# A change to a kernel

A Trainium2 kernel in raw Bass. Each change is traced through the code before it is run; then its result is given, and at the end why.

## The inputs

From the reference program:

~~~python
D_MODEL = 1024
BATCH = 1
SEQ = 512
DEPTH = 4
DEC_BATCH = 8
DEC_SEQ = 1
PAST_LEN = 256
PAGE_SIZE = 128
N_MIXERS = 3
POOL_WINDOWS = (2, 4, 8, 16)
N_POOL_GROUPS = len(POOL_WINDOWS)
POOL_GROUP = D_MODEL // N_POOL_GROUPS
POOL_HIST = max(POOL_WINDOWS) - 1
CONV_WIDTH = 31
CONV_HIST = CONV_WIDTH - 1
N_HEADS = 8
HEAD_DIM = D_MODEL // N_HEADS
QK_DIM = HEAD_DIM // 2
D_FF = -(-8 * D_MODEL // (3 * 256)) * 256
QBLOCK = 128
NORM_EPS = 1e-6
MASK_VALUE = -1e30
N_POOL_LAYERS = len(range(0, DEPTH, N_MIXERS))
N_CONV_LAYERS = len(range(1, DEPTH, N_MIXERS))
N_ATTN_LAYERS = len(range(2, DEPTH, N_MIXERS))
kernel_name = "pool_conv_diffattn_hybrid_step"
~~~

The reference program's inputs, by name, type and shape:

~~~text
x_prompt: float32 [1, 512, 1024]
x_sample: float32 [8, 1, 1024]
state_pool: float32 [2, 8, 15, 1024]
state_conv: float32 [1, 8, 30, 1024]
cache_k: float32 [1, 20, 128, 8, 2, 64]
cache_v: float32 [1, 20, 128, 8, 128]
page_table: int32 [8, 2]
norm_mix: float32 [4, 1024]
norm_ffn: float32 [4, 1024]
pool_w: float32 [2, 4, 256, 256]
pool_scale: float32 [2, 1024]
conv_w_in: float32 [1, 1024, 2048]
conv_b_in: float32 [1, 2048]
conv_dw: float32 [1, 31, 1024]
conv_dw_b: float32 [1, 1024]
conv_ln_g: float32 [1, 1024]
conv_ln_b: float32 [1, 1024]
conv_w_out: float32 [1, 1024, 1024]
conv_b_out: float32 [1, 1024]
attn_w_qkv: float32 [1, 1024, 3072]
attn_q_norm: float32 [1, 64]
attn_k_norm: float32 [1, 64]
attn_lq1: float32 [1, 64]
attn_lk1: float32 [1, 64]
attn_lq2: float32 [1, 64]
attn_lk2: float32 [1, 64]
attn_subln: float32 [1, 128]
attn_w_o: float32 [1, 1024, 1024]
ffn_w_gate: float32 [4, 1024, 2816]
ffn_w_up: float32 [4, 1024, 2816]
ffn_w_down: float32 [4, 2816, 1024]
~~~

## The kernel

This version passes the check below. Parts that the changes do not touch are left out, as marked.

~~~python
import math
from contextlib import ExitStack
import numpy as np
import concourse.bass as bass
from concourse import mybir
F32 = mybir.dt.float32
F32R = mybir.dt.float32r
I32 = mybir.dt.int32
ALU = mybir.AluOpType
ACT = mybir.ActivationFunctionType
AX = mybir.AxisListType
P = 128
D = 1024
KT = D // P
SEQ, DEC = 512, 8
T = SEQ + DEC
HALF = T // 2
# ... lines 18 to 22 left out
HIST_P, HIST_C, TAPS = 15, 30, 31
# ... lines 24 to 100 left out
DVE_TILES, POOL_TILES, PE_TILES = (1, 3), (0, 2), (4, 5, 6, 7)
SHIFTS, ROUNDS = 4, 8
ZW = SEQ + SHIFTS * (ROUNDS - 1)
TAPS_IN_LOOP = (0, 4, 10, 17, 23, 30, 46, 62)
PRODUCTS_IN_LOOP = (4, 12, 20, 28, 36, 44, 56, 62)
BY_SP = 8
# ... lines 107 to 135 left out
def trunk_step(nc, x_prompt, x_sample, state_pool, state_conv, cache_k, cache_v, page_table,
# ... lines 137 to 143 left out
    with ctx:
# ... lines 145 to 165 left out
        sq = fixed("sq", [P, 2, T])
# ... lines 167 to 171 left out
        avg = fixed("avg", [P, P])
# ... lines 173 to 254 left out
        conv = take("conv", [P, KT, T])
# ... lines 256 to 270 left out
        def shift(j, f):
            s, c = divmod(f, 4)
            n = ZW if s < SHIFTS - 1 else ZW - SHIFTS
            return glu_z[j % 2][32 * s:32 * s + 32, c, 0:n], glu[32 * c:32 * c + 32, PE_TILES[j], s:s + n]
# ... lines 275 to 330 left out
        acc = nc.alloc_psum_tensor("acc", [P, 4, 512], F32)
# ... lines 332 to 335 left out
        def sem(name):
            return ctx.enter_context(nc.semaphore(name))
# ... lines 338 to 355 left out
        ready0 = sem("ready0")
        stored, moved, last_stored = sem("stored"), sem("moved"), sem("last_stored")
        act_seq, dve_seq, pool_seq = sem("act_seq"), sem("dve_seq"), sem("pool_seq")
        mix_hi_ok, mix_lo_ok = sem("mix_hi_ok"), sem("mix_lo_ok")
# ... lines 360 to 368 stand in the diff
        nsq_ready, nrm_ready, nrm_ln, nrm_exp = sem("nsq_ready"), sem("nrm_ready"), sem("nrm_ln"), sem("nrm_exp")
        qkn_ready, t_ready, t_taken = sem("qkn_ready"), sem("t_ready"), sem("t_taken")
        qk_ready, s_taken, max_ready, exp_done, a_ready, at_ready, at_taken, pv_done = (
            sem(n) for n in ("qk_ready", "s_taken", "max_ready", "exp_done", "a_ready", "at_ready", "at_taken", "pv_done"))
# ... lines 373 to 390 left out
        XS = ((xn0, xn0_hi, xn0_lo, slice(0, 4)), (xn0, xn0_hi, xn0_lo, slice(4, 8)), (xt, xt_hi, xt_lo, 1),
# ... lines 392 to 400 left out
        def block_bank(J, b):
            return (pair[:, J % 2, 0:HALF], bank6[:, 0:HALF], None, acc[:, 2, 0:HALF], None, acc[:, 3, 0:HALF], None)[b if b % 2 else 0]
# ... lines 403 to 410 left out
        def smp_bank(q):
            return acc[:, 1, :] if q else bank7[:]
        def halves(t):
            return t.rearrange("p (h c) -> p h c", h=2)
        def sample_taps(k):
            return vec[:, V_DW:V_DW + TAPS * KT].rearrange("p (w k) -> p k w", k=KT)[:, k].unsqueeze(2)\
                .to_broadcast([P, KT // 2, DEC, TAPS])
        def sample_bias(k):
            return vec[:, V_DWB + k.start:V_DWB + k.stop].unsqueeze(2).to_broadcast([P, KT // 2, DEC])
        TP = {"start": 0, "conv": 12, "pool1": 18, "end": 34}
        @block.sync
        def _(sp):
            def into_raw(slot, src, cols):
                sp.dma_start(raw[:, slot, 0:cols].rearrange("p (k c) -> p k c", c=src.shape[-1]), src).then_inc(landed[slot], 16)
            def load(n, src, cols=1024):
                if n.start >= 4:
                    sp.wait_ge(split_lo, n.start - 3)
                into_raw(raw_of(n).slot(4), src, cols)
# ... lines 429 to 433 left out
            def load_ffn(layer):
                base = UNIT[f"ffn{layer}"]
                base_load = raw_of(At(base)).start
                def gate_up(g, f):
                    return tiles((ffn_w_gate, ffn_w_up)[g][layer], 0, KT, slice(f * P, (f + 1) * P))
                def down_tile(half, d):
                    k0, k1 = ((0, 6), (6, FH))[d % 2]
                    return tiles(ffn_w_down[layer], FH * half + k0, FH * half + k1, slice(d // 2 * P, (d // 2 + 1) * P))
# ... lines 442 to 462 left out
            for rows in (slice(0, DEC), slice(96, P)):
# ... lines 464 to 468 left out
            load_ffn(0)
            def shifted(j):
                i = PE_TILES[j]
# ... lines 472 to 478 stand in the diff
            for i in range(KT):
                for half in range(2):
                    table[i][half] = sp.value_load(page_table[i:i + 1, half:half + 1], min_val=0, max_val=cache_k.shape[1] - 1)
                    load(At(UNIT["conv_in"] + 2 * i + half), tiles(conv_w_in[0], 0, KT, slice(half * D + i * P, half * D + (i + 1) * P)))
# ... lines 483 to 488 left out
                    for s in range(SHIFTS):
                        for c in range(4):
                            sp.dma_start(taps_z[32 * s:32 * s + 32, c], taps_t[32 * c:32 * c + 32, s]).then_inc(taps_in, 16)
# ... lines 492 to 499 stand in the diff
                    sp.dma_start(dst[:, j, :], cache[0, bass.ds(table[b][j], 1)].rearrange("o p h d -> p (o h d)")).then_inc(landed_sem, 16)
            ck = cache_k.rearrange("l n p h c d -> l n p h (c d)")
            for h in range(HEADS):
                for j in range(3):
                    load(At(UNIT["qkv"] + 3 * h + j), tiles(attn_w_qkv[0], 0, KT, slice(j * D + h * P, j * D + (h + 1) * P)))
# ... lines 505 to 509 left out
            for i in range(4):
                load(At(UNIT["w_o"] + i), tiles(attn_w_o[0], 0, KT, slice(i * P, (i + 1) * P)))
# ... lines 512 to 528 left out
            for i in range(4, KT):
                load(At(UNIT["w_o"] + i), tiles(attn_w_o[0], 0, KT, slice(i * P, (i + 1) * P)))
# ... lines 531 to 546 left out
        def _(pe):
            def half_products(m, h, w_tile, s, k_hi, k_lo, start, stop):
                b = 2 * m.slot(2) + h
                for t, (w, v) in enumerate(((w_hi[s], k_hi), (w_hi[s], k_lo), (w_lo[s], k_hi))):
                    last = pe.matmul(acc[:, b, 0:HALF], w[:, w_tile * P:(w_tile + 1) * P],
                                     v[:, h * HALF:(h + 1) * HALF],
# ... lines 553 to 558 left out
            def unit(n, m, hi, lo, k0=0, k1=KT, kn_=KT, before=None):
                pe.wait_ge(split_lo, (n + 1).v)
                if k0 == 0 and (m.i is not None or m.start >= 2):
                    pe.wait_ge(evacuated, (m + -1).v)
                for k in range(k0, k1):
                    if before is not None:
# ... lines 565 to 567 left out
            def means(r):
                pe.wait_ge(sq_added, 8 * r)
                pe.wait_ge(rstd_ready, r)
                for h in range(2):
                    last = pe.matmul(pair[:, h, 0:HALF], avg[:], sqacc[:, h * HALF:(h + 1) * HALF], start=True, stop=True)
# ... lines 573 to 581 left out
            def batch(b, parts, dst=None):
                if b >= 2:
                    pe.wait_ge(tp_taken, b - 1)
                to = bank[b % 2]
# ... lines 586 to 589 left out
            def token_means():
# ... lines 591 to 594 left out
                pe.matmul(pair[0:DEC, 1, 8:10], sqacc[:, SEQ:T], avg[:, 0:2], start=True, stop=True).then_inc(mean_ready, 1)
# ... lines 596 to 602 left out
            def pool(q):
                u, m0, mix = UNIT[f"pool{q}"], TILE[f"pool{q}"], MIX[f"pool{q}"]
                x_tok = POOL_IN[q][0]
                def bands(m):
# ... lines 607 to 612 left out
                    cols = slice(m * P, (m + 1) * P)
# ... lines 614 to 620 left out
                def samples():
                    pe.matmul(smp_bank(q)[:, 0:DEC], avg[0:DEC, :], smp_diag[:], start=True, stop=True).then_inc(smp_full, 1)
# ... lines 623 to 692 left out
            def start_tile(n, k, to, taken):
                if taken:
                    pe.wait_ge(tp_taken, taken)
                for b in range(4):
                    pe.wait_ge(rows_in[b], 16)
                    last = pe.transpose(to[:, b * P:(b + 1) * P], x_rows[:, b, k * P:(k + 1) * P], ident)
# ... lines 699 to 705 left out
            def ffn(layer):
# ... lines 707 to 710 left out
                def block(J, b):
# ... lines 712 to 715 left out
                    for k in range(4):
                        cols = slice(k * P, (k + 1) * P)
                        for t, (w, v) in enumerate(((hi, x_hi), (hi, x_lo), (lo, x_hi))):
                            last = pe.matmul(block_bank(J, b), w[:, cols], v[:, k, :], start=k + t == 0 and b in (0, 1, 3, 5),
# ... lines 720 to 762 left out
            def turn_tile(layer, m0, m):
# ... lines 764 to 766 left out
                for b in range(4):
                    last = pe.transpose(bank6[:, b * P:(b + 1) * P], src[:, b * P:(b + 1) * P], ident)
                last.then_inc(tp_full, 1)
                pe.wait_ge(tp_taken, tb)
# ... lines 771 to 779 stand in the diff
                        last = pe.matmul(to[32 * c:32 * c + 32, :], diag_z[j % 3][0:rows, r, c, :],
                                         glu_z[j % 2][0:rows, c, SHIFTS * r:SHIFTS * r + SEQ], start=r == 0, stop=r == ROUNDS - 1)
                last.then_inc(tile_stacked, 1)
            def conv_mixer():
                u, m0 = UNIT["conv_in"], TILE["conv_in"]
                for i in range(KT):
                    for half in range(2):
# ... lines 787 to 791 left out
                        if n == 12:
                            pe.wait_ge(tp_taken, TP["conv"] + 4)
# ... lines 794 to 796 left out
                    if i in (1, 2):
                        pe.wait_ge(hist_in, 48)
                        for b in range(2 * i - 2, 2 * i):
                            batch(TP["conv"] + b, [(240 * k + 120 * t, chist_rows[:, t, (2 * b + k) * P:(2 * b + k + 1) * P])
                                                   for k in range(2) for t in range(2)])
                pe.wait_ge(conv_dve_ready, 1)
                stacked(2, pair[:, 0, :])
                pe.wait_ge(glu_ready, KT)
# ... lines 805 to 836 stand in the diff
                    for h in range(2):
                        last = pe.matmul(pair[:, h, 0:HALF], avg[:], glu[:, k, h * HALF:(h + 1) * HALF],
                                         start=k == 0, stop=k == KT - 1)
                last.then_inc(cvar, 1)
# ... lines 841 to 844 left out
                for k in range(KT + 2):
                    for i, t in ((0, k), (1, k - 2)):
                        if 0 <= t < KT:
                            if i == 0:
                                pe.wait_ge(mix_hi_ok, MIX["conv"] + t + 1)
                                for w in (w_hi, w_lo):
                                    for h in range(2):
                                        pe.matmul(acc[:, h, 0:HALF], w[0][:, t * P:(t + 1) * P], mix_hi[:, t, h * HALF:(h + 1) * HALF],
                                                  start=t == 0 and w is w_hi, stop=False)
                                pe.wait_ge(mix_lo_ok, MIX["conv"] + t + 1)
                                for h in range(2):
                                    last = pe.matmul(acc[:, h, 0:HALF], w_hi[0][:, t * P:(t + 1) * P],
                                                     mix_lo[:, t, h * HALF:(h + 1) * HALF], start=False, stop=t == KT - 1)
# ... lines 858 to 863 left out
            def attention():
                u, m0 = UNIT["qkv"], TILE["qkv"]
                pe.wait_ge(consts_in, 16)
                def stats(i):
# ... lines 868 to 875 left out
                    for t in range(2):
                        last = pe.matmul(pair[:, t, 0:HALF], blk, sq[:, 0, t * HALF:(t + 1) * HALF], start=True, stop=True)
# ... lines 878 to 959 left out
                pe.wait_ge(tp_taken, TP["conv"] + 6)
# ... lines 961 to 975 left out
                for h in range(HEADS + 2):
                    def mid():
# ... lines 978 to 989 left out
                    def mid():
# ... lines 991 to 1005 left out
                    def mid():
# ... lines 1007 to 1089 left out
        def _(act):
# ... lines 1091 to 1095 left out
            def split(n, cols=1024):
                q = raw_of(n)
                act.wait_ge(landed[q.slot(4)], (q.turn(4).v + 1) * 16)
                if n.start >= 2:
                    act.wait_ge(units_done, (n + -1).v)
                act.activation(w_hi[n.slot(2)][:, 0:cols], raw[:, q.slot(4), 0:cols], ACT.Copy).then_inc(split_hi, 1)
            def squares(r, m, c):
                if r > 1 or m.start >= 2:
                    act.wait_ge(sq_added, m.v + (8 * r - 9))
                act.activation(sq[:, c % 2, :], tile_of(x, m), ACT.Square).then_inc(sq_ready, 1)
# ... lines 1106 to 1200 left out
            def ffn(layer):
# ... lines 1202 to 1228 left out
                def copy_begun(J, b):
# ... lines 1230 to 1234 left out
                    act.activation(begun[b // 2][:], pair[:, J % 2, 0:HALF], ACT.Copy).then_inc(begun_ok, 1)
# ... lines 1236 to 1265 left out
                def join(j, ahead, last):
                    J, f = PAIRS * layer + j, PLAIN + j
                    for b in range(7):
                        if b == 6:
# ... lines 1270 to 1272 left out
                            act.activation(silu2[:, HALF:T], silu2[:, HALF:T], ACT.Silu).then_inc(sg_ready, 1)
# ... lines 1274 to 1290 left out
                def down_first():
                    for c in range(KT):
                        n = At(u + DOWN[0] + 2 * c)
                        if c + 1 < KT:
                            split(n + 2, 768)
                            split(n + 3, 640)
# ... lines 1297 to 1306 left out
                def down(i):
                    for c in range(4):
                        n, m = at(u + DOWN[1] + 2 * c, 8, i), at(c, 4, i)
                        last = i != 0 and c == 3 if layer >= 2 else False
                        if n.i is not None or n.start + 2 < UNITS:
                            split(n + 2, 1024 if layer < 2 and c == 3 or last else 768)
# ... lines 1313 to 1316 left out
                        if n.i is not None or n.start + 3 < UNITS:
                            split(n + 3, 1024 if layer < 2 and c == 3 or last else 640)
                        if layer < 2 or layer == 2 and m.start < KT - 1:
                            updated(r + 1, m0 + DOWN_M[1], m, c, gain)
                for half in range(2):
                    for j in PAIRS_OF[half]:
                        last = j == PAIRS_OF[half][-1]
                        def ahead(b):
                            if not last:
                                high(j + 1, b)
                            elif b in (4, 6):
                                split(At(u + DOWN[half] + b // 2 - 2), (768, 640)[b // 2 - 2])
# ... lines 1329 to 1341 left out
            def take_turned(layer, m):
                tb = TP["pool1" if layer == 2 else "end"] + 2 * m
                cols = slice(m * P, (m + 1) * P)
                if layer == 2:
                    take_batch(tb, x_turned[:, :, cols], bank6[:, :].rearrange("p (b c) -> p b c", b=4))
                    take_batch(tb + 1, xs_l[:, cols], bank7[0:DEC, 0:P])
# ... lines 1348 to 1350 left out
            def conv_mixer():
# ... lines 1352 to 1355 left out
                def products(f0, f1):
                    for f in range(f0, min(f1, TAPS * len(POOL_TILES))):
                        t, w = divmod(f, TAPS)
                        i = POOL_TILES[t]
                        if w == 0:
                            act.wait_ge(glu_ready, i + 1)
                            act.activation(conv[:, i, 0:SEQ], glu[:, i, 0:SEQ], ACT.Identity, scale=tap(0, i),
                                           bias=vec[:, V_DWB + i:V_DWB + i + 1]).then_inc(prod_ready, 1)
                        else:
                            p = (TAPS - 1) * t + w - 1
                            if p >= 3:
                                act.wait_ge(prod_added, p - 2)
                            act.activation(prod_p[:, p % 3, :], glu[:, i, w:w + SEQ], ACT.Copy, scale=tap(w, i)).then_inc(prod_ready, 1)
                def take_sum(j, summed):
                    k = PE_TILES[j]
# ... lines 1371 to 1382 stand in the diff
                        take_sum(1, bank7)
                    act.wait_ge(evacuated, m0 + 2 * i + 2)
                    if i >= 2:
                        act.wait_ge(glu_ready, i - 1)
                    act.activation(gate_s[:, i % 2, :], act_in[:, 1, :], ACT.Sigmoid,
                                   bias=vec[:, V_BIN + KT + i:V_BIN + KT + i + 1]).then_inc(gate_ready, 1)
                    if i in (1, 2):
# ... lines 1390 to 1401 stand in the diff
                take_sum(2, pair[:, 0, :])
                take_sum(3, acc[:, 2, :])
                for k in range(KT):
                    act.wait_ge(cent, k + 1)
                    act.activation(glu[:, k, 0:T], conv[:, k, :], ACT.Square).then_inc(csq, 1)
                act.wait_ge(cvar, 1)
                step(act.activation(halves(lnb[:]), pair[:, :, 0:HALF], ACT.Ln, bias=eps[:]))
                act.activation(sq[:, 0, :], lnb[:], ACT.Exp, scale=-0.5).then_inc(crstd, 1)
                for k in range(KT):
                    act.wait_ge(cnorm, k + 1)
                    act.activation(conv[:, k, :], glu[:, k, 0:T], ACT.Silu, scale=vec[:, V_LNG + k:V_LNG + k + 1],
                                   bias=vec[:, V_LNB + k:V_LNB + k + 1]).then_inc(cact, 1)
                    act.wait_ge(cact, k + 1)
                    act.activation(mix_hi[:, k, :], conv[:, k, :], ACT.Copy).then_inc(mix_hi_ok, 1)
                for i in range(KT):
                    split(At(UNIT["conv_out"] + i + 2))
                    updated(3, TILE["conv_out"], At(i), i, V_FFN + 8)
            def attention():
                u, m0 = UNIT["qkv"], TILE["qkv"]
                token_scale(4)
                def norm(i, dst):
                    act.wait_ge(nrm_ready, i + 1)
                    act.activation(halves(dst[:]), pair[:, :, 0:HALF], ACT.Ln, bias=eps[:]).then_inc(nrm_ln, 1)
                    act.wait_ge(nrm_ln, i + 1)
                    act.activation(dst[:], dst[:], ACT.Exp, scale=-0.5).then_inc(nrm_exp, 1)
                def square(i, src, m):
# ... lines 1428 to 1430 left out
                    act.activation(sq[:, 0, :], src[:], ACT.Square).then_inc(nsq_ready, 1)
# ... lines 1432 to 1445 left out
                def take_keys(i):
                    for n in range(3 * i, min(3 * i + 2, KEY_BANKS)):
                        act.wait_ge(keys_turned, n + 1)
                        b, p = divmod(n, 4)
                        act.activation(k_place[b][:, :, 2 * p * P:2 * (p + 1) * P], acc[:, n % 4, :].rearrange("p (j c) -> p j c", j=2),
                                       ACT.Copy).then_inc(keys_act, 1)
                def take_head(h):
# ... lines 1453 to 1455 left out
                    act.activation(mix_hi[:, h, 0:SEQ], acc[:, TURN_BANK[h], :], ACT.Copy, scale=sub_gain[:]).then_inc(mix_hi_ok, 1)
                for h in range(HEADS + 2):
                    n = At(u + 3 * h)
                    g = h - 1
                    if h < HEADS:
                        split(n + 2)
                    if 1 <= h <= HEADS:
# ... lines 1463 to 1465 left out
                        for j, to in enumerate((k_tok, v_tok)):
                            act.activation(to[:, g % 2], pair[:, j, :].rearrange("p (b c) -> p b c", b=4), ACT.Copy).then_inc(t_taken, 1)
# ... lines 1468 to 1558 left out
        def _(dve):
# ... lines 1560 to 1564 left out
            def split(n, cols=1024):
                dve.wait_ge(split_hi, (n + 1).v)
                if n.start >= 2:
                    dve.wait_ge(units_done, (n + -1).v)
                dve.tensor_tensor(w_lo[n.slot(2)][:, 0:cols], raw[:, raw_of(n).slot(4), 0:cols],
                                  w_hi[n.slot(2)][:, 0:cols].bitcast(F32), ALU.subtract).then_inc(split_lo, 1)
# ... lines 1571 to 1578 left out
            def pool(q):
# ... lines 1580 to 1586 left out
                def update(m):
# ... lines 1588 to 1594 left out
                    dve.scalar_tensor_tensor(halves(x[:, m, :]), accumulator(At(m0 + m)), vec[:, s:s + 1], halves(x[:, m, :]),
                                             ALU.mult, ALU.add).then_inc(evacuated, 1)
# ... lines 1597 to 1608 left out
                if q == 0:
                    for b in range(2, 4):
                        dve.wait_ge(rows_in[b], 16)
                        dve.tensor_tensor_reduce(out=ss_junk[:, b, :], in0=x_rows[:, b, :], in1=x_rows[:, b, :], scale=1.0, scalar=0.0,
                                                 op0=ALU.mult, op1=ALU.add, accum_out=tok[:, SS + b:SS + b + 1]).then_inc(ss_ready, 1)
# ... lines 1614 to 1684 left out
            def ffn(layer):
# ... lines 1686 to 1691 left out
                def scaled(k):
                    g = vec[:, V_FFN + 8 * layer + k:V_FFN + 8 * layer + k + 1]
                    for h, to in enumerate((xn0, xn1)):
                        cols = slice(h * HALF, (h + 1) * HALF)
# ... lines 1696 to 1703 left out
                def w_sum_2(j):
# ... lines 1705 to 1710 left out
                    dve.tensor_tensor(w_sum[:, 0, :], up[:, 0:512], up[:, 512:1024], ALU.add).then_inc(w_summed, 1)
# ... lines 1712 to 1727 left out
                for c in range(PLAIN):
# ... lines 1729 to 1747 left out
                    if c == 1:
                        dve.wait_ge(x_scaled, layer + 1)
                        dve.wait_ge(stored, 16 * STORED[("pool0", "conv", "attn", "pool1")[layer]])
                        for to, a, b, made in ((xt[:, 0], xn1[:, 0:4], xn0[:, 0:4], 0), (xt[:, 1], xn1[:, 4:8], xt[:, 0], 1),
# ... lines 1752 to 1754 left out
                            dve.tensor_tensor(to, a, b, ALU.subtract).then_inc(x_summed, 1)
# ... lines 1756 to 1779 left out
                def join(j, ahead, last):
                    J, f = PAIRS * layer + j, PLAIN + j
                    gate_0, only_t1, gate_1 = (block_bank(J, b) for b in (1, 3, 5))
                    for b in range(7):
                        dve.wait_ge(blk_done, 7 * J + b + 1)
                        if b == 1:
                            dve.wait_ge(begun_ok, 3 * J + 1)
                            dve.wait_ge(h_ready, FT * layer + f)
                            dve.tensor_tensor(silu2[:, 0:HALF], gate_0, begun[0][:], ALU.add).then_inc(joined, 1)
                        if b == 3:
                            dve.wait_ge(begun_ok, 3 * J + 2)
                            dve.tensor_tensor(with_t1[:], only_t1, begun[1][:], ALU.add).then_inc(joined, 1)
                        if b == 4:
                            dve.wait_ge(begun_ok, 3 * J + 3)
                            dve.tensor_tensor(up_1, only_t1, begun[2][:], ALU.add).then_inc(joined, 1)
                        if b == 5:
                            dve.wait_ge(joined, 4 * J + 2)
                            dve.tensor_tensor(silu2[:, HALF:T], gate_1, with_t1[:], ALU.add).then_inc(joined, 1)
                        if b == 6:
# ... lines 1799 to 1801 left out
                            dve.tensor_tensor(h2[:, 0:HALF], block_bank(J, 6), silu2[:, 0:HALF], ALU.mult).then_inc(h_ready, 1)
# ... lines 1803 to 1812 left out
                def down_first():
                    for c in range(KT):
# ... lines 1815 to 1824 left out
                        dve.tensor_tensor(halves(x[:, c, :]), accumulator(At(c)), halves(x[:, c, :]), ALU.add).then_inc(evacuated, 1)
                        if c + 1 < KT:
                            split(n + 3, 640)
# ... lines 1828 to 1831 left out
                def down(i):
                    for c in range(4):
                        n, m = at(u + DOWN[1] + 2 * c, 8, i), at(c, 4, i)
                        last = i != 0 and c == 3 if layer >= 2 else False
                        if n.i is not None or n.start + 2 < UNITS:
                            split(n + 2, 1024 if layer < 2 and c == 3 or last else 768)
                        dve.wait_ge(units_done, (n + 2).v)
                        out = tile_of(x, m) if layer < 3 else x_out[:, c, :]
                        dve.tensor_tensor(halves(out), accumulator(At(c)), halves(tile_of(x, m)), ALU.add)\
                           .then_inc(evacuated, 1)
                        if n.i is not None or n.start + 3 < UNITS:
                            if layer == 2 and n.i is None and m.start == KT - 1:
                                dve.wait_ge(sq_ready, 48)
                                dve.wait_ge(sq_added, 47)
                                dve.tensor_tensor(sqacc[:], sqacc[:], sq[:, 1, :], ALU.add).then_inc(sq_added, 1)
                            split(n + 3, 1024 if layer < 2 and c == 3 or last else 640)
                        if gain is not None:
                            next_low(XIN[r + 1], m, gain)
                for half in range(2):
                    for j in PAIRS_OF[half]:
                        last = j == PAIRS_OF[half][-1]
                        def ahead(b):
                            if not last:
                                low(j + 1, b)
                            elif b in (4, 6):
                                split(At(u + DOWN[half] + b // 2 - 2), (768, 640)[b // 2 - 2])
# ... lines 1858 to 1868 left out
            def conv_mixer():
# ... lines 1870 to 1874 left out
                step(dve.tensor_copy(by_shift[:, 0:ROUNDS - 1], vec[:, V_DW:V_DW + n].rearrange(
                    "p (r s i) -> p r s i", r=ROUNDS - 1, s=SHIFTS)[:, :, :, PE_TILES[0]:KT]))
                step(dve.memset(by_shift[:, ROUNDS - 1], 0.0))
                dve.tensor_copy(by_shift[:, ROUNDS - 1, 0:SHIFTS - 1], vec[:, V_DW + n:V_DW + TAPS * KT].rearrange(
                    "p (s i) -> p s i", s=SHIFTS - 1)[:, :, PE_TILES[0]:KT]).then_inc(taps_ready, 1)
                def taps(f0, f1):
                    for f in range(f0, f1):
                        t, w = divmod(f, TAPS)
                        i = DVE_TILES[t]
                        tap = vec[:, V_DW + w * KT + i:V_DW + w * KT + i + 1]
                        tap_sum = pair[:, t % 2, :]
                        out = conv[:, i, 0:SEQ] if w == TAPS - 1 else tap_sum
                        if w == 0:
                            ins = dve.tensor_scalar(out, glu[:, i, 0:SEQ], tap, vec[:, V_DWB + i:V_DWB + i + 1], ALU.mult, ALU.add)
                        else:
                            ins = dve.scalar_tensor_tensor(out, glu[:, i, w:w + SEQ], tap, tap_sum, ALU.mult, ALU.add)
                        if w < TAPS - 1:
                            step(ins)
                        else:
                            ins.then_inc(conv_dve_ready, 1)
                for i in range(KT):
                    n = At(u + 2 * i)
                    dve.wait_ge(units_done, (n + 1).v)
                    if i:
# ... lines 1899 to 1909 stand in the diff
                                             gate_s[:, i % 2, :], ALU.add, ALU.mult).then_inc(glu_ready, 1)
# ... lines 1911 to 1922 stand in the diff
                step(dve.tensor_copy(hist_c[:, k, :, HIST_C], glu[:, k, HIST_C + SEQ:HIST_C + T]))
                step(dve.tensor_tensor(prod_s[:], hist_c[:, k], sample_taps(k), ALU.mult))
                step(dve.tensor_reduce(conv[:, k, SEQ:T], prod_s[:], AX.X, ALU.add))
                dve.tensor_tensor(conv[:, k, SEQ:T], conv[:, k, SEQ:T], sample_bias(k), ALU.add).then_inc(conv_s_ready, 1)
                k = slice(0, 4)
# ... lines 1928 to 1937 stand in the diff
                dve.wait_ge(crstd, 1)
                for j in range(KT + 2):
                    if j < KT:
                        dve.tensor_tensor(glu[:, j, 0:T], conv[:, j, :], sq[:, 0, :], ALU.mult).then_inc(cnorm, 1)
                    if j >= 2:
                        k = j - 2
                        dve.wait_ge(mix_hi_ok, MIX["conv"] + k + 1)
                        dve.tensor_tensor(mix_lo[:, k, :], conv[:, k, :], mix_hi[:, k, :].bitcast(F32), ALU.subtract).then_inc(mix_lo_ok, 1)
                u = UNIT["conv_out"]
                for i in range(KT):
                    dve.wait_ge(units_done, u + i + 1)
                    dve.scalar_tensor_tensor(halves(x[:, i, :]), accumulator(At(i)), vec[:, V_BOUT + i:V_BOUT + i + 1],
                                             halves(x[:, i, :]), ALU.add, ALU.add).then_inc(evacuated, 1)
                    split(At(u + i + 2))
                    next_low(XIN[3], At(i), V_FFN + 8)
            def attention():
                u, m0 = UNIT["qkv"], TILE["qkv"]
                dve.wait_ge(rstd_ready, 5)
                def project(h, j, dst):
# ... lines 1957 to 1965 left out
                    split(n + 2)
                def maxima(g, piece):
# ... lines 1968 to 1971 left out
                    for off, i in PIECES[piece]:
                        for c in range(2):
                            w, j = (i + 1) * P, i % 2
                            last = dve.tensor_tensor_reduce(
                                out=s_buf[:, c, off:off + w], in0=pair[:, c, off:off + w], in1=bias_h[:, g % 2, SEQ - w:SEQ],
                                scale=1.0, scalar=-3e38, op0=ALU.add, op1=ALU.max, accum_out=row_scl[:, c, j:j + 1])
# ... lines 1978 to 1980 left out
                def weights(g, piece):
# ... lines 1982 to 1991 left out
                    for off, i in PIECES[piece]:
                        w, j = (i + 1) * P, i % 2
                        dve.wait_ge(dve_seq, seq[0])
                        last = dve.scalar_tensor_tensor(a_buf[:, off:off + w], s_buf[:, 0, off:off + w], row_inv[:, 0, j:j + 1],
                                                        t_buf[:, off:off + w], ALU.mult, ALU.add)
                    last.then_inc(a_ready, 1)
                def take_output(g):
# ... lines 1999 to 2006 left out
                    dve.tensor_reduce(o_ss[:, :, g], o_sq[:].rearrange("p (b c) -> p b c", b=4), AX.X, ALU.add)\
# ... lines 2008 to 2129 left out
                for i in range(KT):
                    dve.wait_ge(units_done, u + i + 1)
                    dve.tensor_tensor(halves(x[:, i, :]), accumulator(At(i)), halves(x[:, i, :]), ALU.add).then_inc(evacuated, 1)
# ... lines 2133 to 2143 left out
        def _(pool_e):
            def add_squares(r):
                for m in range(KT - (r == 6)):
                    pool_e.wait_ge(sq_ready, 8 * r + m - 7)
                    if m == 0:
                        if r > 1:
                            pool_e.wait_ge(mean_ready, r - 1)
                        pool_e.tensor_copy(sqacc[:], sq[:, 0, :]).then_inc(sq_added, 1)
                    else:
                        pool_e.wait_ge(sq_added, 8 * r + m - 8)
                        pool_e.tensor_tensor(sqacc[:], sqacc[:], sq[:, m % 2, :], ALU.add).then_inc(sq_added, 1)
# ... lines 2155 to 2173 left out
            pool_e.memset(avg[:], 1.0 / D).then_inc(ready0, 1)
# ... lines 2175 to 2197 left out
            for q in range(2):
# ... lines 2199 to 2211 left out
                for t, i in enumerate(POOL_TILES):
                    out = conv[:, i, 0:SEQ]
                    for w in range(1, TAPS):
                        p = (TAPS - 1) * t + w - 1
                        if t == 1 and w in DIAGONALS_AT:
# ... lines 2217 to 2219 left out
                            if j == 3:
                                pool_e.wait_ge(tile_stacked, 1)
                            diagonals(j)
                        pool_e.wait_ge(prod_ready, TAPS * t + w + 1)
                        if w > 1:
                            pool_e.wait_ge(prod_added, p)
                        pool_e.tensor_tensor(out, out, prod_p[:, p % 3, :], ALU.add).then_inc(prod_added, 1)
                k = slice(0, 4)
                pool_e.wait_ge(glu_ready, KT)
                pool_e.wait_ge(tp_taken, TP["conv"] + 4)
                pool_e.wait_ge(prod_added, (TAPS - 1) * len(POOL_TILES))
                step(pool_e.tensor_copy(hist_c[:, k, :, HIST_C], glu[:, k, HIST_C + SEQ:HIST_C + T]))
                pool_e.tensor_tensor(prod_s0[:], hist_c[:, k], sample_taps(k), ALU.mult).then_inc(smp_tapped, 1)
# ... lines 2233 to 2237 left out
                def save(dst, h, src):
                    to = dst[:].rearrange("p (g u h) -> p h u g", g=4, u=4)
                    pool_e.tensor_copy(to[:, h, 0:2, :], src[:, SEQ:T].rearrange("p (u g) -> p u g", u=2)).then_inc(saved_s, 1)
                pool_e.wait_ge(consts_in, 16)
                pool_e.wait_ge(stored, 16 * STORED["conv"])
                step(pool_e.memset(q_cols[:], 0.0))
                pool_e.wait_ge(units_done, UNIT["qkv"])
                for h in range(HEADS + 1):
                    if h < HEADS:
                        if h >= 2:
                            pool_e.wait_ge(s_taken, 3 * (h - 1))
                        pool_e.tensor_scalar(bias_h[:, h % 2, :], const[:, C_DIST:C_DIST + SEQ], 2.0 ** -(h + 1) / SCALE, 0.0,
                                             ALU.mult, ALU.add).then_inc(bias_ready, 1)
# ... lines 2251 to 2315 left out
~~~

## The check

Each version is built for the chip and then run in the instruction-level simulator with its race detector on. The run must end, and the outputs must be finite and agree with the reference within bounds. A version can fail by a data race, a semaphore race, a deadlock, NaN or inf, wrong values, a read of memory that it has not written, or a refusal by the build. The simulator fills memory that was never written with NaN and refuses most reads of bytes that still belong to an earlier tile. The race detector takes semaphore waits and drains, with what follows from them, as order. Queue order serves between TensorE's matmuls and transposes, except in the row-tile case below; on another engine it does not order a compute instruction's write after an earlier compute instruction's read, whatever the distance. It also counts as data races, when nothing orders them, two engines on one PSUM bank and 32-partition quadrant, reads included; two matmuls from different row tiles of one tiling mode into one bank and quadrant; and two Pool instructions in which different Q7 cores both read or both write the same 16 partitions, the cores being counted from each operand's start partition. A wait on an engine's compute instruction covers its earlier compute instructions. Most reads of SBUF or PSUM bytes last written under another tensor's name are refused, padding included.

## Change 1, to the kernel above

~~~diff
--- before.py
+++ after.py
@@ -360,9 +360,9 @@
         glu_ready, gate_ready = sem("glu_ready"), sem("gate_ready")
         conv_dve_ready, conv_pe_ready, conv_s_ready = sem("conv_dve_ready"), sem("conv_pe_ready"), sem("conv_s_ready")
         prod_ready, prod_added = sem("prod_ready"), sem("prod_added")
-        glu_in_act = sem("glu_in_act")
+        glu_in_act = [sem(f"glu_in_act{n}") for n in range(2)]
         taps_ready, taps_in, glu_in = sem("taps_ready"), sem("taps_in"), [sem(f"glu_in{n}") for n in range(2)]
-        conv_summed, smp_tapped = sem("conv_summed"), sem("smp_tapped")
+        smp_tapped = sem("smp_tapped")
         diag_ready, tile_stacked = sem("diag_ready"), sem("tile_stacked")
         cmean, cent, csq, cvar, crstd, cnorm, cact = (
             sem(n) for n in ("cmean", "cent", "csq", "cvar", "crstd", "cnorm", "cact"))
@@ -472,7 +472,7 @@
                 sp.wait_ge(glu_ready, i + 1)
                 if j >= 2:
                     sp.wait_ge(tile_stacked, j - 1)
-                for f in range(16 if j < 3 else BY_SP):
+                for f in range(16 if j < 2 else BY_SP):
                     to, src = shift(j, f)
                     sp.dma_start(to, src).then_inc(glu_in[j % 2], 16)
             table = [[None, None] for b in range(DEC)]
@@ -492,8 +492,8 @@
             shifted(0)
             for i in range(KT):
                 load(At(UNIT["conv_out"] + i), tiles(conv_w_out[0], 0, KT, slice(i * P, (i + 1) * P)))
-                if i in (1, 3, 5):
-                    shifted((i + 1) // 2)
+                if i in (1, 3, 4):
+                    shifted((1, 3, 4).index(i) + 1)
             load_ffn(1)
             def page(dst, cache, b, landed_sem):
                 for j in range(2):
@@ -771,9 +771,9 @@
                 pe.transpose(bank7[0:DEC, 0:P], src[:, SEQ:T], ident).then_inc(tp_full, 1)
             def stacked(j, to):
                 pe.wait_ge(diag_ready, j + 1)
-                pe.wait_ge(glu_in[j % 2], 256 * (j // 2) + 16 * (16 if j < 3 else BY_SP))
-                if j == 3:
-                    pe.wait_ge(glu_in_act, 16 * (16 - BY_SP))
+                pe.wait_ge(glu_in[j % 2], 256 * (j // 2) + 16 * (16 if j < 2 else BY_SP))
+                if j >= 2:
+                    pe.wait_ge(glu_in_act[j - 2], 16 * (16 - BY_SP))
                 for r in range(ROUNDS):
                     rows = P if r < ROUNDS - 1 else 32 * (SHIFTS - 1)
                     for c in range(4):
@@ -805,32 +805,35 @@
                 pe.wait_ge(conv_pe_ready, 2)
                 for b in range(2):
                     tails(TP["conv"] + 4 + b, glu, SEQ, TAIL_C, b)
-                def mean_of(src, h):
-                    return pe.matmul(acc[:, h, 0:HALF], avg[:], src[:, h * HALF:(h + 1) * HALF],
-                                     start=src is sources[0], stop=src is last_tile)
-                sources = [conv[:, 4, :], conv[:, 5, :], conv[:, 2, :], conv[:, 6, :], sq[:, 1, :]]
-                last_tile = conv[:, KT - 1, :]
-                mean_of(sources[0], 0)
-                mean_of(sources[1], 0)
-                pe.wait_ge(prod_added, (TAPS - 1) * len(POOL_TILES))
-                mean_of(sources[2], 0)
+                MEAN_ORDER = (4, 0, 1, 5, 6, 2, 3, 7)
+                def mean_of(i):
+                    for h, cols in ((0, slice(0, HALF)), (1, slice(HALF, SEQ))):
+                        pe.matmul(acc[:, h, 0:cols.stop - cols.start], avg[:], conv[:, i, cols],
+                                  start=i == MEAN_ORDER[0], stop=i == MEAN_ORDER[-1])
+                def sample_means():
+                    for i in range(KT):
+                        last = pe.matmul(acc[:, 1, SEQ - HALF:HALF], avg[:], conv[:, i, SEQ:T], start=i == 0, stop=i == KT - 1)
+                    return last
+                pe.wait_ge(prod_added, TAPS - 1)
+                for i in MEAN_ORDER[0:4]:
+                    mean_of(i)
                 stacked(3, acc[:, 2, :])
                 pe.wait_ge(conv_pe_ready, 3)
-                mean_of(sources[3], 0)
-                pe.wait_ge(conv_summed, 2)
-                mean_of(sources[4], 0)
+                mean_of(MEAN_ORDER[4])
+                pe.wait_ge(prod_added, (TAPS - 1) * len(POOL_TILES))
+                mean_of(MEAN_ORDER[5])
+                pe.wait_ge(conv_dve_ready, 2)
+                mean_of(MEAN_ORDER[6])
                 pe.wait_ge(rstd_ready, 3)
                 pe.wait_ge(conv_pe_ready, 4)
-                mean_of(last_tile, 0)
+                mean_of(MEAN_ORDER[7])
                 u, m0 = UNIT["conv_out"], TILE["conv_out"]
                 pe.wait_ge(split_hi, u + 1)
                 def filler(n):
                     for k in range(n):
                         pe.matmul(acc[:, 3, 0:HALF], w_hi[0][:, k % KT * P:(k % KT + 1) * P], xin_hi[:, k % KT, 0:HALF], start=True, stop=True)
-                pe.wait_ge(conv_summed, 4)
-                for src in sources:
-                    mean_of(src, 1)
-                mean_of(last_tile, 1).then_inc(cmean, 1)
+                pe.wait_ge(conv_s_ready, 2)
+                sample_means().then_inc(cmean, 1)
                 filler(8)
                 for k in range(KT):
                     pe.wait_ge(csq, k + 1)
@@ -1371,12 +1374,19 @@
                     act.wait_ge(tile_stacked, j + 1)
                     act.activation(conv[:, k, 0:SEQ], summed[:], ACT.Identity,
                                    bias=vec[:, V_DWB + k:V_DWB + k + 1]).then_inc(conv_pe_ready, 1)
+                def copies(j, f0, f1):
+                    act.wait_ge(glu_ready, PE_TILES[j] + 1)
+                    act.wait_ge(tile_stacked, j - 1)
+                    for f in range(f0, f1):
+                        to, src = shift(j, f)
+                        act.dma_start(to, src).then_inc(glu_in_act[j - 2], 16)
                 for i in range(KT):
                     n = At(u + 2 * i)
                     split(n + 2)
                     if i:
                         products(PRODUCTS_IN_LOOP[i - 1], (PRODUCTS_IN_LOOP[i - 1] + PRODUCTS_IN_LOOP[i]) // 2)
-                    split(n + 3)
+                    if i < KT - 1:
+                        split(n + 3)
                     if i == 6:
                         take_sum(0, bank6)
                     if i == 7:
@@ -1390,12 +1400,17 @@
                         for b in range(2 * i - 2, 2 * i):
                             take_batch(TP["conv"] + b, hist_c[:, 2 * b:2 * b + 2, :, 0:HIST_C],
                                        bank[b % 2][:, 0:480].rearrange("p (k b j) -> p k b j", k=2, b=DEC))
-                    products((PRODUCTS_IN_LOOP[i - 1] + PRODUCTS_IN_LOOP[i]) // 2 if i else 0, PRODUCTS_IN_LOOP[i])
-                act.wait_ge(glu_ready, KT)
-                act.wait_ge(tile_stacked, 2)
-                for f in range(BY_SP, 16):
-                    to, src = shift(3, f)
-                    act.dma_start(to, src).then_inc(glu_in_act, 16)
+                    f0 = (PRODUCTS_IN_LOOP[i - 1] + PRODUCTS_IN_LOOP[i]) // 2 if i else 0
+                    if i == 6:
+                        products(f0, f0 + 2)
+                        copies(2, BY_SP, BY_SP + 4)
+                        products(f0 + 2, f0 + 4)
+                        copies(2, BY_SP + 4, 16)
+                        f0 += 4
+                    if i == 7:
+                        split(n + 3)
+                        copies(3, BY_SP, 16)
+                    products(f0, PRODUCTS_IN_LOOP[i])
                 act.wait_ge(stored, 16 * STORED["pool0"])
                 for b in range(2):
                     take_batch(TP["conv"] + 4 + b, stage[0:TAIL_C, 512 * b:512 * b + 512], bank[b % 2][0:TAIL_C, :])
@@ -1899,11 +1914,16 @@
                         dve.wait_ge(glu_ready, i)
                     dve.tensor_tensor(halves(act_in[:, 0, :]), accumulator(At(0)), halves(rstd[:]), ALU.mult).then_inc(evacuated, 1)
                     split(n + 2)
-                    if i >= 2:
-                        taps(TAPS_IN_LOOP[i - 1], (TAPS_IN_LOOP[i - 1] + TAPS_IN_LOOP[i]) // 2)
+                    mid = (TAPS_IN_LOOP[i - 1] + TAPS_IN_LOOP[i]) // 2 if 2 <= i < KT - 1 else TAPS_IN_LOOP[i - 1]
+                    if 2 <= i < KT - 1:
+                        taps(TAPS_IN_LOOP[i - 1], mid)
                     dve.wait_ge(units_done, (n + 2).v)
                     dve.tensor_tensor(halves(act_in[:, 1, :]), accumulator(At(1)), halves(rstd[:]), ALU.mult).then_inc(evacuated, 1)
-                    split(n + 3)
+                    if i < KT - 1:
+                        split(n + 3)
+                    else:
+                        taps(mid, mid + 1)
+                        mid += 1
                     dve.wait_ge(gate_ready, i + 1)
                     dve.wait_ge(evacuated, m0 + 2 * i + 1)
                     dve.scalar_tensor_tensor(glu[:, i, HIST_C:HIST_C + T], act_in[:, 0, :], vec[:, V_BIN + i:V_BIN + i + 1],
@@ -1911,12 +1931,9 @@
                     if i >= 1:
                         if i == 1:
                             dve.wait_ge(glu_ready, i + 1)
-                        taps((TAPS_IN_LOOP[i - 1] + TAPS_IN_LOOP[i]) // 2 if i >= 2 else 0, TAPS_IN_LOOP[i])
-                dve.wait_ge(prod_added, TAPS - 1)
-                dve.wait_ge(conv_dve_ready, 2)
-                dve.tensor_tensor(sq[:, 1, 0:SEQ], conv[:, 0, 0:SEQ], conv[:, 1, 0:SEQ], ALU.add).then_inc(conv_summed, 1)
-                dve.wait_ge(conv_summed, 1)
-                dve.tensor_tensor(sq[:, 1, 0:SEQ], sq[:, 1, 0:SEQ], conv[:, 3, 0:SEQ], ALU.add).then_inc(conv_summed, 1)
+                        if i == KT - 1:
+                            split(n + 3)
+                        taps(mid if i >= 2 else 0, TAPS_IN_LOOP[i])
                 dve.wait_ge(glu_ready, KT)
                 dve.wait_ge(tp_taken, TP["conv"] + 4)
                 k = slice(4, KT)
@@ -1928,10 +1945,6 @@
                 dve.wait_ge(smp_tapped, 1)
                 step(dve.tensor_reduce(conv[:, k, SEQ:T], prod_s0[:], AX.X, ALU.add))
                 dve.tensor_tensor(conv[:, k, SEQ:T], conv[:, k, SEQ:T], sample_bias(k), ALU.add).then_inc(conv_s_ready, 1)
-                dve.wait_ge(conv_s_ready, 2)
-                dve.tensor_tensor(sq[:, 1, SEQ:T], conv[:, 0, SEQ:T], conv[:, 1, SEQ:T], ALU.add).then_inc(conv_summed, 1)
-                dve.wait_ge(conv_summed, 3)
-                dve.tensor_tensor(sq[:, 1, SEQ:T], sq[:, 1, SEQ:T], conv[:, 3, SEQ:T], ALU.add).then_inc(conv_summed, 1)
                 dve.wait_ge(cmean, 1)
                 for k in range(KT):
                     dve.tensor_tensor(halves(conv[:, k, :]), halves(conv[:, k, :]), acc[:, 0:2, 0:HALF], ALU.subtract).then_inc(cent, 1)
~~~

### Trace

1. Hunks in order.
 - Semaphores: `glu_in_act` becomes two; `conv_summed` is removed.
 - `shifted(j)`: SP makes 16 copies for j<2 and 8 for j=2,3.
 - The `conv_out` load loop calls `shifted(3)` at i=4 instead of 5.
 - `stacked`: new counts on `glu_in`, and `glu_in_act[j-2]` for j>=2.
 - PE means: eight tiles accumulated into `acc` banks 0 and 1 over columns 0:260 and 260:512; the decode columns go separately into bank 1, columns 252:260.
 - ACT: new `copies`, called at i=6 and i=7; at i=7 `split(n + 3)` moves after the gate; `products` ranges are recut.
 - DVE: at i=7 the taps and `split(n + 3)` are reordered; the sums into `sq[:, 1]` are removed.

2. Copy counts. `glu_in[0]` receives 16*16=256 for j=0 and 8*16=128 for j=2; the wait for j=2 is 256*1+16*8=384. `glu_in[1]` gives the same 384 for j=3. `glu_in_act[0]` and `[1]` each get f=8..15, which is 128, and the wait is 16*8=128. For j=2 ACT issues 8..11 then 12..15, so every f is covered once. Each wait is for the full total; the Trainium skill's DMA page warns that a partial count can pass early when several DMAs in flight share a semaphore. Could j=2 increments meet the j=0 wait of 256? SP issues j=2 only after `tile_stacked` >= 1, which follows that wait.

3. Hazards of the ACT copies. j=2 reads `glu` tile 6 and writes `glu_z[0]`. `act.wait_ge(glu_ready, PE_TILES[j] + 1)` is 7, so tile 6 is written. `act.wait_ge(tile_stacked, j - 1)` is 1, so the matmuls of `stacked(0)` have read `glu_z[0]`, and the j=0 copies landed before that. For j=3 the values are 8 and 2, on `glu_z[1]`. The later overwrite of `glu` by the Square activations waits for `cent`, after `cmean`, after `stacked(2)` and `stacked(3)`, which waited for the copies. That closes both ends of the lifetime.

4. Does ACT at i=6 stop on something that needs ACT? `glu_ready` 7 needs DVE at i=6, which needs `gate_ready` 7, issued by ACT just before. DVE's `split(n + 3)` at i=6 needs `split_hi` already posted by ACT earlier in that trip. `tile_stacked` 1 was already awaited by `take_sum(0, bank6)`. At i=7, ACT posts gate 8, then `split(n + 3)`, then waits for `glu_ready` 8 and `tile_stacked` 2; `take_sum(1, bank7)` already waited for 2. DVE at i=7 runs `taps(46,47)`, waits for the gate, writes glu tile 7, and only then waits for `split_hi` of n+3. No cycle there.

5. Splits. With conv_in unit 0 as 0, n+3 at i=7 is 17, conv_out unit 1. ACT order stays 16, 17, then 18 at the conv_out loop; DVE likewise. Split 17 waits `units_done` for unit 15, which ran before the gate. Its raw load is issued before `shifted(1)` on SP, so it does not hang on later SP waits.

6. SP order. Loads 18 and 19 need 15 and 16 splits, made in trip i=6 at the latest; `shifted(2)` follows. Load 20 needs 17 splits, made by `split(n + 2)` at i=7. `shifted(3)` then waits for `glu_ready` 8 and `tile_stacked` 2. Does anything before that need load 21? Splits beyond 19 belong to the conv_out loop after the means, so no. `(1, 3, 4).index(i) + 1` gives 1, 2, 3.

7. Ranges. `products` at i=6: 44..50 before, then f0=50: 50..52, 52..54, 54..56. At i=7: 56..59, then 59..62. All 62 are made once, in order. `taps`: at i=6 30..38 and 38..46; at i=7 mid=46, `taps(46,47)`, mid=47, `taps(47,62)`. At i=1 the expression uses 0..4; at i=0 `mid` indexes -1 but is unused.

8. Mean inputs. Order 4,0,1,5,6,2,3,7. Tiles 4 and 5 come from `conv_pe_ready` 2; tile 0 from `prod_added` 30; tile 1 from `conv_dve_ready` 1, awaited before `stacked(2)`; 6 from `conv_pe_ready` 3; 2 from `prod_added` 60; 3 from `conv_dve_ready` 2; 7 from `conv_pe_ready` 4. The decode columns of all tiles come from `conv_s_ready` 2. Prompt matmuls stop at `SEQ`, so they do not touch columns DVE is still writing.

9. Means in PSUM. Bank 1 is now opened earlier. Its last reader was DVE's `accumulator(At(0))` at i=7; `pe.wait_ge(glu_ready, KT)` follows a later DVE instruction, so that read is covered. Prompt columns 260:512 fill 0:252; the decode columns fill 252:260, so DVE's `acc[:, 0:2, 0:HALF]` matches tokens 0..519. `sample_means` starts with `start=i == 0`, which clears the bank's written bits while 0:252 holds finished sums. Is that sum lost? The Trainium skill's PSUM page says only bits are cleared, not data, and no later matmul adds to those columns before DVE reads them: the prompt group ended with tile 7. `stacked(3)` uses bank 2 and `filler` bank 3, so the open groups are untouched.

10. Waits removed with the `conv_summed` block: `prod_added` 30, `conv_dve_ready` 2, `conv_s_ready` 2 on DVE. The centring reads and overwrites all of `conv` after `cmean`, which PE posts after waiting for every producer; PE's own reads finish with it, as matmuls complete in order. `pair[:, 1]`, used by taps until `conv_dve_ready` 2, is rewritten for the variance after PE waited on that value; `pair[:, 0]` after `conv_pe_ready` 3. `sq[:, 1]` loses its writer and its reader together. DVE's next instruction, the `hist_c` copy, touches other bytes than the last tap. Where `prod_s` lies is in left-out lines; its write follows a `step` later than the taps.

11. New order at DVE i=7: `taps(46,47)` writes `pair[:, 1]` through `step`; the glu instruction reads `act_in`, still ordered by `evacuated` and `gate_ready`. ACT products recut at i=6 keep their `prod_added` waits, and Pool's remaining products all arrive without needing `stacked(3)`.

12. Forecast: no fault is found. The riskiest access is the second group in bank 1 beside the finished prompt sums; it is closed by the bits-only clear and by the prompt group ending at `MEAN_ORDER[-1]` beforehand. The ACT copies come next, closed by `tile_stacked, j - 1`. The version should pass.

Verdict before the run: it passes the check (chance of passing: 86 in 100).

### Result

The version passed the check. It also gave the right result on a Trainium2 chip.

## Why change 1 passed

A near version failed with a semaphore race:

~~~text
SemaphoreRace: Activation (I-19540) increments semaphore 160:glu_in_act from 128 to 144 and is not ordered after PE (I-5477)'s wait for it >= 128, which can be met by Activation (I-19503) (incremented it to 16), Activation (I-19504) (incremented it to 32), Activation (I-19505) (incremented it to 48), Activation (I-19506) (incremented it to 64), Activation (I-19513) (incremented it to 80), Activation (I-19514) (incremented it to 96), Activation (I-19515) (incremented it to 112), Activation (I-19516) (incremented it to 128) and also by Activation (I-19504) (incremented it to 32), Activation (I-19505) (incremented it to 48), Activation (I-19506) (incremented it to 64), Activation (I-19513) (inc [cut]
~~~

From that version to this one:

~~~diff
--- before.py
+++ after.py
@@ -361,5 +361,5 @@
         conv_dve_ready, conv_pe_ready, conv_s_ready = sem("conv_dve_ready"), sem("conv_pe_ready"), sem("conv_s_ready")
         prod_ready, prod_added = sem("prod_ready"), sem("prod_added")
-        glu_in_act = sem("glu_in_act")
+        glu_in_act = [sem(f"glu_in_act{n}") for n in range(2)]
         taps_ready, taps_in, glu_in = sem("taps_ready"), sem("taps_in"), [sem(f"glu_in{n}") for n in range(2)]
         smp_tapped = sem("smp_tapped")
@@ -774,5 +774,5 @@
                 pe.wait_ge(glu_in[j % 2], 256 * (j // 2) + 16 * (16 if j < 2 else BY_SP))
                 if j >= 2:
-                    pe.wait_ge(glu_in_act, 16 * (16 - BY_SP) * (j - 1))
+                    pe.wait_ge(glu_in_act[j - 2], 16 * (16 - BY_SP))
                 for r in range(ROUNDS):
                     rows = P if r < ROUNDS - 1 else 32 * (SHIFTS - 1)
@@ -1380,5 +1380,5 @@
                     for f in range(f0, f1):
                         to, src = shift(j, f)
-                        act.dma_start(to, src).then_inc(glu_in_act, 16)
+                        act.dma_start(to, src).then_inc(glu_in_act[j - 2], 16)
                 for i in range(KT):
                     n = At(u + 2 * i)
~~~

The change could most easily break where ACT issues the j=3 copies while those for j=2 may still be in flight. `copies(3, BY_SP, 16)` waits only for `glu_ready` 8 and `tile_stacked` 2, and neither shows that PE has passed its wait in `stacked(2)`. The line that keeps this right is `glu_in_act = [sem(f"glu_in_act{n}") for n in range(2)]`, with `.then_inc(glu_in_act[j - 2], 16)` and a wait of 16*8=128 on each.

The near version had one semaphore and waits of 128*(j-1), so 128 and then 256. Its message names eight increments to 128, issued as four and four (I-19503 to I-19506, I-19513 to I-19516), which fits `copies(2, ...)`. I-19540, taking it from 128 to 144, is likely the first j=3 copy, and it is not ordered after PE (I-5477)'s wait for 128. The printed alternative set begins without I-19503, so a j=3 completion could stand in for a missing j=2 one.

The message supplies the rule. The Trainium skill's DMA page agrees: one semaphore per in-flight slot. `glu_in` may stay shared because SP issues j=2 after `tile_stacked` 1, hence after PE's wait for 256.

The trace in hindsight. The forecast was right. Step 2 decided the semaphore question by count: eight copies, 128, on each `glu_in_act`, and `glu_in` at 256 then 384. It tested reuse of `glu_in` with `tile_stacked`, but did not ask why `glu_in_act` needed two semaphores. With one, `tile_stacked` 2 from step 3 would not have ordered the j=3 increments after the j=2 wait; that was the sharper risk than the bank 1 group ranked first in step 12.

Step 9's second group in bank 1 is supported by the pass and the chip result. Step 10 left the place of `prod_s` open in left-out lines; the pass settles it for the checker.

To carry over. When a change lets a second batch of DMAs start before the consumer's wait on the first batch has passed, check that each batch counts on its own semaphore, or that the second batch's issue waits on something that follows that wait or follows all the increments that it counts.
